# A change to a kernel

A Trainium2 kernel in Tile. Each change is traced through the code before it is run; then its result is given, and at the end why.

## The inputs

From the reference program:

~~~python
D_MODEL = 1024
BATCH = 1
SEQ = 1024
DEPTH = 1
D_INNER = 2 * D_MODEL
D_ATTN = D_INNER // 2
D_SSM = D_INNER - D_ATTN
SB_HEAD_DIM = 64
SB_HEADS = D_ATTN // SB_HEAD_DIM
SSM_HEAD_DIM = 64
SSM_HEADS = D_SSM // SSM_HEAD_DIM
SSM_GROUPS = 2
SSM_STATE = 128
CONV_WIDTH = 4
SSD_CHUNK = 128
Q_BLOCK = 128
NORM_EPS = 1e-6
D_XBC = D_SSM + 2 * SSM_GROUPS * SSM_STATE
D_PROJ = 4 * D_ATTN + D_XBC + SSM_HEADS + D_SSM
DT_MIN = 1e-3
DT_MAX = 1e-1
kernel_name = "hybrid_stickbreak_ssd_layer"
_drawn_inputs = setup_inputs
def setup_inputs(seed: int = 0) -> dict:
    key = jax.random.key(seed)
    ks = jax.random.split(key, 16)
    f = jnp.float32
    nrm = jax.random.normal
    x = nrm(ks[0], (BATCH, SEQ, D_MODEL), f)
    c = nrm(ks[1], (BATCH, D_MODEL), f)
    w_ada = nrm(ks[2], (DEPTH, D_MODEL, 3 * D_MODEL), f) * D_MODEL ** -0.5
    b_ada = 0.02 * nrm(ks[3], (DEPTH, 3 * D_MODEL), f)
    norm_in_gain = 1.0 + 0.1 * nrm(ks[4], (DEPTH, D_MODEL), f)
    w_in = nrm(ks[5], (DEPTH, D_MODEL, D_PROJ), f) * D_MODEL ** -0.5
    conv_w = nrm(ks[6], (DEPTH, CONV_WIDTH, D_XBC), f) * CONV_WIDTH ** -0.5
    conv_b = 0.02 * nrm(ks[7], (DEPTH, D_XBC), f)
    dt0 = jnp.exp(jax.random.uniform(ks[8], (DEPTH, SSM_HEADS), f, math.log(DT_MIN), math.log(DT_MAX)))
    dt_bias = dt0 + jnp.log(-jnp.expm1(-dt0))
    a_log = jnp.log(jax.random.uniform(ks[9], (DEPTH, SSM_HEADS), f, 1.0, 16.0))
    d_skip = 1.0 + 0.1 * nrm(ks[10], (DEPTH, SSM_HEADS), f)
    sb_norm_gain = 1.0 + 0.1 * nrm(ks[11], (DEPTH, D_ATTN), f)
    ssm_norm_gain = 1.0 + 0.1 * nrm(ks[12], (DEPTH, D_SSM), f)
    w_out = nrm(ks[13], (DEPTH, D_INNER, D_MODEL), f) * D_INNER ** -0.5
    norm_f_gain = 1.0 + 0.1 * nrm(ks[14], (D_MODEL,), f)
    return {"x": x, "c": c, "w_ada": w_ada, "b_ada": b_ada, "norm_in_gain": norm_in_gain,
            "w_in": w_in, "conv_w": conv_w, "conv_b": conv_b, "dt_bias": dt_bias,
            "a_log": a_log, "d_skip": d_skip, "sb_norm_gain": sb_norm_gain,
            "ssm_norm_gain": ssm_norm_gain, "w_out": w_out, "norm_f_gain": norm_f_gain}
def setup_inputs(seed=0):
    import zlib
    import numpy as np
    out = dict(_drawn_inputs(seed))
    spreads = {}
    factors = {'conv_b': 7.982, 'd_skip': 4.35}
    for name, (base, spread) in spreads.items():
        noise = np.random.default_rng([zlib.crc32(name.encode()), seed]).standard_normal(out[name].shape)
        drawn = base * np.exp(spread * noise) if base else spread * noise
        out[name] = jnp.asarray(drawn.astype(out[name].dtype))
    for name, factor in factors.items():
        out[name] = (out[name] * factor).astype(out[name].dtype)
    return out
~~~

## The kernel

This version passes the check below. Lines that stand in the diff are not repeated here, as marked.

~~~python
from contextlib import ExitStack
import concourse.bass as bass
import concourse.tile as tile
from concourse import mybir
from concourse.masks import make_identity
from concourse._compat import with_exitstack
F32 = mybir.dt.float32
F32R = mybir.dt.float32r
AF = mybir.ActivationFunctionType
ALU = mybir.AluOpType
AX = mybir.AxisListType
P = 128
S = 1024
D = 1024
KT = 8
TB = 8
HALF = 512
DP = 6672
EPS = 1e-6
C_Q, C_K, C_V, C_Z, C_XBC, C_DT, C_ZS = 0, 1024, 2048, 3072, 4096, 5632, 5648
@with_exitstack
def hybrid_layer_kernel(
    ctx: ExitStack,
    tc: tile.TileContext,
    x: bass.AP,
    c: bass.AP,
    w_ada: bass.AP,
    b_ada: bass.AP,
    norm_in_gain: bass.AP,
    w_in: bass.AP,
    conv_w: bass.AP,
    conv_b: bass.AP,
    dt_bias: bass.AP,
    a_log: bass.AP,
    d_skip: bass.AP,
    sb_norm_gain: bass.AP,
    ssm_norm_gain: bass.AP,
    w_out: bass.AP,
    norm_f_gain: bass.AP,
    out: bass.AP,
):
    nc = tc.nc
    V, A, G, T, SP = nc.vector, nc.scalar, nc.gpsimd, nc.tensor, nc.sync
    cp = ctx.enter_context(tc.tile_pool(name="cp", bufs=1))
    hp = ctx.enter_context(tc.tile_pool(name="hp", bufs=1))
    wp = ctx.enter_context(tc.tile_pool(name="wp", bufs=2))
    sp = ctx.enter_context(tc.tile_pool(name="sp", bufs=2))
    dr = ctx.enter_context(tc.tile_pool(name="dr", bufs=1, space=bass.MemoryType.DRAM))
    pj = ctx.enter_context(tc.tile_pool(name="pj", bufs=3, space=bass.MemoryType.PSUM))
    pz = ctx.enter_context(tc.tile_pool(name="pz", bufs=2, space=bass.MemoryType.PSUM))
    pt = ctx.enter_context(tc.tile_pool(name="pt", bufs=2, space=bass.MemoryType.PSUM))
    pv = ctx.enter_context(tc.tile_pool(name="pv", bufs=1, space=bass.MemoryType.PSUM))
    uid = [0]
    def mk(pool, tag, shape, dtype=F32, bufs=None):
        uid[0] += 1
        kw = {} if bufs is None else {"bufs": bufs}
        return pool.tile(shape, dtype, tag=tag, name=f"{tag}_{uid[0]}", **kw)
    def const(name, shape, dtype=F32):
        return cp.tile(shape, dtype, tag=name, name=name)
    def big(dtype=F32):
# ... lines 61 to 79 stand in the diff
    A.dma_start(rows[8:24, :], b_ada[:, 0:2048].rearrange("o (k p) -> (o k) p", p=P))
    A.dma_start(rows[24:32, :], norm_in_gain.rearrange("o (k p) -> (o k) p", p=P))
    A.dma_start(rows[32:80, :], conv_w.rearrange("o t (k p) -> (o t k) p", p=P))
    A.dma_start(rows[80:92, :], conv_b.rearrange("o (k p) -> (o k) p", p=P))
    A.dma_start(rows[92:100, :], sb_norm_gain.rearrange("o (k p) -> (o k) p", p=P))
    A.dma_start(rows[100:108, :], ssm_norm_gain.rearrange("o (k p) -> (o k) p", p=P))
    dsk = const("dsk", [8, 2])
    A.dma_start(dsk, d_skip.rearrange("o (k e) -> (o k) e", e=2))
    dsk_rows = const("dsk_rows", [8, P])
    V.tensor_copy(dsk_rows.rearrange("k (e r) -> k e r", e=2),
                  dsk.unsqueeze(2).broadcast_to([8, 2, 64]))
    dtb = const("dtb", [P, 16])
# ... lines 92 to 97 stand in the diff
    V.tensor_copy(cols, pr[:, :P])
    pr = bank(pv, "pv")
    T.transpose(pr[:, :8], dsk_rows, ident[0:8, 0:8])
    dcol = const("dcol", [P, 8])
    V.tensor_copy(dcol, pr[:, :8])
    cw = const("cw", [P, 60])
    V.tensor_scalar_mul(cw, cols[:, 32:92], 0.5)
    cact = const("cact", [P, 8])
    A.activation(cact, cols[:, 0:8], AF.Tanh, scale=0.5)
    V.scalar_tensor_tensor(cact, cact, 1.0, cols[:, 0:8], op0=ALU.add, op1=ALU.mult)
    V.tensor_scalar_mul(cact, cact, 0.5)
# ... lines 109 to 114 stand in the diff
    for i in range(TB):
# ... lines 116 to 121 stand in the diff
        A.activation(rstd[:, i:i + 1], ssq[:, i:i + 1], AF.Sqrt, scale=1.0 / D, bias=eps_t[:, 0:1])
        V.reciprocal(rstd[:, i:i + 1], rstd[:, i:i + 1])
# ... lines 124 to 138 stand in the diff
        V.tensor_scalar(gsc[:, k:k + 1], gsc[:, k:k + 1], 1.0, cols[:, 24 + k:25 + k],
                        op0=ALU.add, op1=ALU.mult)
        hh = hp.tile([P, S], F32R, tag=f"hh{k}", name=f"hh{k}")
        hl = hp.tile([P, S], F32R, tag=f"hl{k}", name=f"hl{k}")
        hf = mk(sp, "at", [P, S], bufs=2)
        for hb in range(2):
            ptt = bank(pt, "pt")
            for q in range(4):
                i = hb * 4 + q
                T.transpose(ptt[:, q * P:(q + 1) * P], xt[i][:, k * P:(k + 1) * P], ident)
# ... lines 149 to 212 stand in the diff
    den = tmp3[:, 1, :]
    V.tensor_scalar_add(den, ex, 2.0)
    V.reciprocal(den, den)
    V.tensor_tensor(ex, ex, den, op=ALU.mult)
    usq = den
    V.tensor_tensor(usq, ex, ex, op=ALU.mult)
    ser = tmp3[:, 2, :]
    NT = 10
    V.tensor_scalar(ser, usq, 1.0 / (2 * NT + 1), 1.0 / (2 * NT - 1), op0=ALU.mult, op1=ALU.add)
    for n in range(NT - 2, -1, -1):
        V.tensor_tensor(ser, ser, usq, op=ALU.mult)
        V.tensor_scalar_add(ser, ser, 1.0 / (2 * n + 1))
    V.tensor_tensor(ser, ser, ex, op=ALU.mult)
    dt_t = const("dt_t", [P, TB, 16])
# ... lines 227 to 233 stand in the diff
    T.matmul(pr[:, 0:P], tri, ldf, start=True, stop=True)
    T.matmul(pr[:, P:2 * P], trigt, ldf, start=True, stop=True)
    T.matmul(pr[:, 2 * P:3 * P], ldf, tri, start=True, stop=True)
    acum = const("acum", [P, TB, 16])
    V.tensor_copy(acum.rearrange("p i h -> p (i h)"), pr[:, 0:P])
    dte = const("dte", [P, TB, 16])
    A.activation(dte.rearrange("p i h -> p (i h)"), pr[:, P:2 * P], AF.Exp)
    acT = mk(sp, "cbm", [P, 2, P], bufs=2)[:, 0, :]
# ... lines 242 to 273 stand in the diff
            ts_ = slice(ch * P, (ch + 1) * P)
            abc = mk(sp, "be", [P, 8, P], bufs=3)
            r0 = ch * 16 + 8 * g
            A.dma_start(abc, acT_d[r0:r0 + 8, :].unsqueeze(0).broadcast_to([P, 8, P]))
            m = mk(sp, "at", [P, 8, P], bufs=2)
            for h in range(8):
                V.tensor_scalar(m[:, h, :], abc[:, h, :], acum[:, ch, 8 * g + h:8 * g + h + 1], 0.0,
                                op0=ALU.subtract, op1=ALU.min)
            A.activation(m, m, AF.Exp)
            A.activation(abc, abc, AF.Exp)
            cd = mk(sp, "cd", [P, 8], bufs=2)
            V.tensor_copy(cd, abc[:, :, P - 1])
            pc = bank(pt, "pt")
            T.matmul(pc[:, 0:P], Bt[:, ts_], Ct[:, ts_], start=True, stop=True)
            T.transpose(pc[:, P:2 * P], Bt[:, ts_], ident)
            cbm = mk(sp, "cbm", [P, 2, P], bufs=2)
            V.tensor_tensor(cbm[:, 0, :], pc[:, 0:P], tri, op=ALU.mult)
            V.tensor_copy(cbm[:, 1, :], pc[:, P:2 * P])
            V.tensor_tensor(m, m, cbm[:, 0:1, :].broadcast_to([P, 8, P]), op=ALU.mult)
            px = bank(pt, "pt")
            for j in range(4):
                T.transpose(px[:, j * P:(j + 1) * P], xs[4 * g + j][:, ts_], ident)
            xd = mk(sp, "yo", [P, 2, 8, 64], bufs=2)
            V.tensor_tensor(xd[:, 0], px.rearrange("p (h r) -> p h r", r=64),
                            dt_t[:, ch, hs].unsqueeze(2).broadcast_to([P, 8, 64]), op=ALU.mult)
            py = bank(pz, "pz")
            if ch > 0:
                G.tensor_tensor(abc, abc, Ct[:, ts_].unsqueeze(1).broadcast_to([P, 8, P]), op=ALU.mult)
            for j in range(4):
                for e in range(2):
                    h = 2 * j + e
                    po = py[64 * e:64 * e + 64, j * P:(j + 1) * P]
                    T.matmul(po, xd[:, 0, h, :], m[:, h, :], start=True, stop=(ch == 0))
                if ch > 0:
                    for e in range(2):
                        h = 2 * j + e
                        po = py[64 * e:64 * e + 64, j * P:(j + 1) * P]
                        T.matmul(po, st[:, h, :], abc[:, h, :], start=False, stop=True)
            for j in range(4):
                jj = 4 * g + j
                V.scalar_tensor_tensor(xs[jj][:, ts_], xs[jj][:, ts_], dcol[:, jj:jj + 1],
                                       py[:, j * P:(j + 1) * P], op0=ALU.mult, op1=ALU.add)
            if ch < TB - 1:
                G.tensor_tensor(xd[:, 1], xd[:, 0],
                                dte[:, ch, hs].unsqueeze(2).broadcast_to([P, 8, 64]), op=ALU.mult)
                pst = bank(pv, "pv")
                T.matmul(pst, cbm[:, 1, :], xd[:, 1].rearrange("p h r -> p (h r)"), start=True, stop=True)
                nst = mk(sp, "st", [P, 8, 64], bufs=2)
                psv = pst.rearrange("p (h r) -> p h r", r=64)
                if ch == 0:
                    V.tensor_copy(nst, psv)
                else:
# ... lines 326 to 333 stand in the diff
            A.activation(th[:, sl], ps[b], AF.Tanh, scale=0.5)
            V.scalar_tensor_tensor(th[:, sl], th[:, sl], 1.0, ps[b], op0=ALU.add, op1=ALU.mult)
        V.tensor_tensor(xs[j], xs[j], th, op=ALU.mult)
        SP.dma_start(u_d[j], xs[j])
        if j == 0:
            A.activation(sq_s, xs[j], AF.Square)
        else:
# ... lines 341 to 350 stand in the diff
            T.matmul(pr_[:, i:i + 1], sq[:, i * P:(i + 1) * P], ones[:, 0:1], start=True, stop=True)
        r = const(name, [P, TB])
# ... lines 353 to 369 stand in the diff
            sl = slice(b * HALF, (b + 1) * HALF)
            for e in range(2):
                lo, hi = 64 * e, 64 * e + 64
                ol, oh = 64 * (1 - e), 64 * (1 - e) + 64
# ... lines 374 to 380 stand in the diff
        for b in range(2):
            sl = slice(b * HALF, (b + 1) * HALF)
            for e in range(2):
# ... lines 384 to 440 stand in the diff
            else:
                sq = mk(sp, "th", [P, S], bufs=1)
                A.activation(sq[:, sl], pav, AF.Square)
# ... lines 444 to 490 stand in the diff
            for n, (y, w) in enumerate(((yh, w_h[k]), (yh, w_l[k]), (yl, w_h[k]))):
# ... lines 492 to 526 stand in the diff
        A.activation(sq, r, AF.Square, accum_out=fs[:, i:i + 1])
        A.activation(fs[:, i:i + 1], fs[:, i:i + 1], AF.Sqrt, scale=1.0 / D, bias=eps_t[:, 0:1])
        V.reciprocal(fs[:, i:i + 1], fs[:, i:i + 1])
        V.scalar_tensor_tensor(r, r, fs[:, i:i + 1], gf_b, op0=ALU.mult, op1=ALU.mult)
        SP.dma_start(out[0, i * P:(i + 1) * P, :], r)
_INS = ["x", "c", "w_ada", "b_ada", "norm_in_gain", "w_in", "conv_w", "conv_b", "dt_bias", "a_log",
        "d_skip", "sb_norm_gain", "ssm_norm_gain", "w_out", "norm_f_gain"]
_OUTS = [((1, S, D), "float32")]
def kernel(**inputs):
    import numpy as _np
    import concourse.bacc as _bacc
    import concourse.tile as _tile
    from concourse import mybir as _mybir
    from concourse.bass_utils import run_bass_kernel_spmd as _run
    nc = _bacc.Bacc("TRN2", target_bir_lowering=False, num_devices=1)
    arrays, args = {}, []
    for name in _INS:
        a = _np.ascontiguousarray(inputs[name])
        arrays[f"in_{name}_dram"] = a
        args.append(nc.dram_tensor(f"in_{name}_dram", a.shape, _mybir.dt.from_np(a.dtype), kind="ExternalInput").ap())
    for i, (shape, dtype) in enumerate(_OUTS):
        dt = _mybir.dt.from_np(_np.dtype(dtype))
        args.append(nc.dram_tensor(f"out_{i}_dram", shape, dt, kind="ExternalOutput").ap())
    with _tile.TileContext(nc) as tc:
        hybrid_layer_kernel(tc, *args)
    r = _run(nc, [arrays], core_ids=[0])
    got = tuple(r.results[0][f"out_{i}_dram"] for i in range(len(_OUTS)))
    return got[0]
~~~

## The check

Each version is built for the chip and then run in the instruction-level simulator with its race detector on. The run must end, and the outputs must be finite and agree with the reference within bounds. A version can fail by a data race, a semaphore race, a deadlock, NaN or inf, wrong values, a read of memory that it has not written, or a refusal by the build. The simulator fills memory that was never written with NaN and refuses most reads of bytes that still belong to an earlier tile. Tile gives a tile its slot at its first write; tiles of one tag take their slots in the order in which the code first writes them, while other ready work may be reordered; a deadlock over slots is found when the kernel is built.

## Change 1, to the kernel above

~~~diff
--- before.py
+++ after.py
@@ -61,19 +61,6 @@
         return mk(sp, "big", [P, S], dtype, bufs=8)
     def bank(pool, tag):
         return mk(pool, tag, [P, HALF])
-    ident = const("ident", [P, P])
-    make_identity(nc, ident)
-    ones = const("ones", [P, P])
-    G.memset(ones, 1.0)
-    tri = const("tri", [P, P])
-    G.affine_select(out=tri, in_=ones, compare_op=ALU.is_ge, fill=0.0, base=0,
-                    pattern=[[1, P]], channel_multiplier=-1)
-    trigt = const("trigt", [P, P])
-    G.affine_select(out=trigt, in_=ones, compare_op=ALU.is_gt, fill=0.0, base=0,
-                    pattern=[[-1, P]], channel_multiplier=1)
-    eps_t = const("eps_t", [P, 2])
-    G.memset(eps_t[:, 0:1], EPS)
-    G.memset(eps_t[:, 1:2], 4.0 * EPS)
     rows = mk(sp, "cbm", [P, 2, P], bufs=2)[:, 0, :]
     G.memset(rows, 0.0)
     A.dma_start(rows[0:8, :], c.rearrange("o (k p) -> (o k) p", p=P))
@@ -92,6 +79,19 @@
     A.dma_start(dtb, dt_bias.broadcast_to([P, 16]))
     alog = const("alog", [P, 16])
     A.dma_start(alog, a_log.broadcast_to([P, 16]))
+    ident = const("ident", [P, P])
+    make_identity(nc, ident)
+    ones = const("ones", [P, P])
+    G.memset(ones, 1.0)
+    tri = const("tri", [P, P])
+    G.affine_select(out=tri, in_=ones, compare_op=ALU.is_ge, fill=0.0, base=0,
+                    pattern=[[1, P]], channel_multiplier=-1)
+    trigt = mk(sp, "cbm", [P, 2, P], bufs=2)[:, 0, :]
+    G.affine_select(out=trigt, in_=ones, compare_op=ALU.is_gt, fill=0.0, base=0,
+                    pattern=[[-1, P]], channel_multiplier=1)
+    eps_t = const("eps_t", [P, 2])
+    G.memset(eps_t[:, 0:1], EPS)
+    G.memset(eps_t[:, 1:2], 4.0 * EPS)
     pr = bank(pv, "pv")
     T.transpose(pr[:, :P], rows, ident)
     cols = const("cols", [P, P])
@@ -109,6 +109,84 @@
     aneg = const("aneg", [P, 16])
     A.activation(aneg, alog, AF.Exp)
     V.tensor_scalar_mul(aneg, aneg, -1.0)
+    def run(gen):
+        for _ in gen:
+            pass
+    def chain(*gens):
+        for g_ in gens:
+            yield from g_
+    def weave(*parts):
+        live = [[g_, tot, 0.0] for g_, tot in parts]
+        while live:
+            it = min(live, key=lambda z: z[2] / z[1])
+            try:
+                it[2] += next(it[0])
+            except StopIteration:
+                live.remove(it)
+    h_hi, h_lo = [None] * KT, [None] * KT
+    def split_w(raw, hi_ap, lo_ap):
+        A.copy(hi_ap, raw)
+        G.tensor_tensor(lo_ap, raw, hi_ap.bitcast(F32), op=ALU.subtract)
+    def wtile(dtype, tag):
+        return mk(wp, tag, [P, S], dtype)
+    def load_f(col):
+        raw = wtile(F32, "raw")
+        SP.dma_start(raw[:, :KT * P].rearrange("p (k f) -> p k f", f=P),
+                     w_in[0][:, col:col + P].rearrange("(k p) f -> p k f", p=P))
+        return raw
+    def split_f(raw):
+        n = KT * P
+        whi, wlo = wtile(F32R, "whi"), wtile(F32R, "wlo")
+        split_w(raw[:, :n], whi[:, :n], wlo[:, :n])
+        return whi, wlo
+    def mm_f(ps, whi, wlo, k):
+        ws = slice(k * P, (k + 1) * P)
+        for n, (w, h) in enumerate(((whi, h_hi[k]), (whi, h_lo[k]), (wlo, h_hi[k]))):
+            for b in range(2):
+                T.matmul(ps[b], w[:, ws], h[:, b * HALF:(b + 1) * HALF],
+                         start=(k == 0 and n == 0), stop=(k == KT - 1 and n == 2))
+    def inproj_f(col, res):
+        whi, wlo = split_f(load_f(col))
+        ps = [bank(pj, "pj"), bank(pj, "pj")]
+        for k in range(KT):
+            mm_f(ps, whi, wlo, k)
+            yield 1.3
+        res.append(ps)
+    def inproj_v(vc, with_dt, v_tiles, dt_raw):
+        n = 272 if with_dt else 256
+        wts = {}
+        for k0, k1 in (((0, 3), (3, 6), (6, 8)) if with_dt else ((0, 4), (4, 8))):
+            nk = k1 - k0
+            if k0 < 6:
+                raw, whi, wlo = wtile(F32, "raw"), wtile(F32R, "whi"), wtile(F32R, "wlo")
+            else:
+                raw = mk(sp, "th", [P, S], bufs=1)
+                whi, wlo = mk(sp, "yo", [P, S], F32R, bufs=2), mk(sp, "yo", [P, S], F32R, bufs=2)
+            rv = raw[:, :nk * n].rearrange("p (k f) -> p k f", f=n)
+            rs = slice(k0 * P, k1 * P)
+            SP.dma_start(rv[:, :, :256], w_in[0][rs, C_V + vc * 256:C_V + (vc + 1) * 256]
+                         .rearrange("(k p) f -> p k f", p=P))
+            if with_dt:
+                SP.dma_start(rv[:, :, 256:272], w_in[0][rs, C_DT:C_DT + 16]
+                             .rearrange("(k p) f -> p k f", p=P))
+            split_w(raw[:, :nk * n], whi[:, :nk * n], wlo[:, :nk * n])
+            for k in range(k0, k1):
+                wts[k] = (whi, wlo, slice((k - k0) * n, (k - k0 + 1) * n))
+        for i in range(TB):
+            ps = bank(pj, "pj")
+            ts_ = slice(i * P, (i + 1) * P)
+            for k in range(KT):
+                whi, wlo, ws = wts[k]
+                T.matmul(ps[:, :n], h_hi[k][:, ts_], whi[:, ws], start=(k == 0), stop=False)
+                T.matmul(ps[:, :n], h_hi[k][:, ts_], wlo[:, ws], start=False, stop=False)
+                T.matmul(ps[:, :n], h_lo[k][:, ts_], whi[:, ws], start=False, stop=(k == KT - 1))
+            for j in range(2):
+                A.copy(v_tiles[j][:, i * P:(i + 1) * P], ps[:, j * P:(j + 1) * P])
+            if with_dt:
+                V.tensor_tensor(dt_raw[:, i, :], ps[:, 256:272], dtb, op=ALU.add)
+            yield 2.6
+    def v_alloc():
+        return [mk(sp, "v", [P, S], bufs=3) for _ in range(2)]
     xt = []
     ssq = const("ssq", [P, TB])
     rstd = const("rstd", [P, TB])
@@ -116,6 +194,25 @@
         t = big()
         SP.dma_start(t, x[0, i * P:(i + 1) * P, :])
         xt.append(t)
+    def aw_tile(k, s):
+        n = 2 * k + s
+        if n < 8:
+            tag = f"h{'hl'[s]}{7 - k}"
+            return hp.tile([P, KT, P], F32, tag=tag, name=f"aw{n}")
+        tag, bufs = (("bc", 4), ("be", 3), ("bc", 4), ("be", 3), ("bc", 4), ("be", 3), ("bc", 4), ("v", 3))[n - 8]
+        return mk(sp, tag, [P, KT, P], bufs=bufs)
+    aws = []
+    first = []
+    for k in range(KT):
+        pair = []
+        for s in range(2):
+            aw = aw_tile(k, s)
+            SP.dma_start(aw, w_ada[0][:, s * D + k * P:s * D + (k + 1) * P]
+                         .rearrange("(k p) f -> p k f", p=P))
+            pair.append(aw)
+        aws.append(pair)
+        if k < 2:
+            first.append(load_f(C_XBC + (10 if k == 0 else 8) * P))
     for i in range(TB):
         junk = mk(sp, "om", [P, 1028], bufs=2)
         A.activation(junk[:, :S], xt[i], AF.Square, accum_out=ssq[:, i:i + 1])
@@ -124,15 +221,14 @@
         V.tensor_scalar_mul(xt[i], xt[i], rstd[:, i:i + 1])
     shc = const("shc", [P, 8])
     gsc = const("gsc", [P, 8])
-    h_hi, h_lo = [], []
+    first = [split_f(r_) for r_ in first]
+    ps_c = [bank(pj, "pj"), bank(pj, "pj")]
+    ps_b = [bank(pj, "pj"), bank(pz, "pz")]
     for k in range(KT):
         pa = bank(pv, "pv")
         for s in range(2):
-            aw = mk(sp, "be", [P, KT, P], bufs=3)
-            SP.dma_start(aw, w_ada[0][:, s * D + k * P:s * D + (k + 1) * P]
-                         .rearrange("(k p) f -> p k f", p=P))
             for kk in range(KT):
-                T.matmul(pa[:, s:s + 1], aw[:, kk, :], cact[:, kk:kk + 1],
+                T.matmul(pa[:, s:s + 1], aws[k][s][:, kk, :], cact[:, kk:kk + 1],
                          start=(kk == 0), stop=(kk == KT - 1))
         V.tensor_tensor(shc[:, k:k + 1], pa[:, 0:1], cols[:, 8 + k:9 + k], op=ALU.add)
         V.tensor_tensor(gsc[:, k:k + 1], pa[:, 1:2], cols[:, 16 + k:17 + k], op=ALU.add)
@@ -149,64 +245,50 @@
             sl = slice(hb * HALF, (hb + 1) * HALF)
             A.activation(hf[:, sl], ptt, AF.Identity, scale=gsc[:, k:k + 1], bias=shc[:, k:k + 1])
         V.tensor_copy(hh, hf)
-        (V if k % 2 else G).tensor_tensor(hl, hf, hh.bitcast(F32), op=ALU.subtract)
-        h_hi.append(hh)
-        h_lo.append(hl)
-    def split_w(raw, hi_ap, lo_ap):
-        A.copy(hi_ap, raw)
-        G.tensor_tensor(lo_ap, raw, hi_ap.bitcast(F32), op=ALU.subtract)
-    def wtile(dtype, tag):
-        return mk(wp, tag, [P, 1088], dtype)
-    def inproj_f(col):
-        raw, whi, wlo = wtile(F32, "raw"), wtile(F32R, "whi"), wtile(F32R, "wlo")
-        n = KT * P
-        SP.dma_start(raw[:, :n].rearrange("p (k f) -> p k f", f=P),
-                     w_in[0][:, col:col + P].rearrange("(k p) f -> p k f", p=P))
-        split_w(raw[:, :n], whi[:, :n], wlo[:, :n])
-        ps = [bank(pj, "pj"), bank(pj, "pj")]
-        for k in range(KT):
-            ws = slice(k * P, (k + 1) * P)
-            for w, hs in ((whi, (h_hi[k], h_lo[k])), (wlo, (h_hi[k],))):
-                for hi_i, h in enumerate(hs):
-                    for b in range(2):
-                        T.matmul(ps[b], w[:, ws], h[:, b * HALF:(b + 1) * HALF],
-                                 start=(k == 0 and w is whi and hi_i == 0),
-                                 stop=(k == KT - 1 and w is wlo))
-        return ps
-    def inproj_v(vc, with_dt, v_tiles, dt_raw):
-        n = 272 if with_dt else 256
-        wts = []
-        for kh in range(2):
-            raw, whi, wlo = wtile(F32, "raw"), wtile(F32R, "whi"), wtile(F32R, "wlo")
-            rv = raw[:, :4 * n].rearrange("p (k f) -> p k f", f=n)
-            rs = slice(kh * HALF, (kh + 1) * HALF)
-            SP.dma_start(rv[:, :, :256], w_in[0][rs, C_V + vc * 256:C_V + (vc + 1) * 256]
-                         .rearrange("(k p) f -> p k f", p=P))
-            if with_dt:
-                SP.dma_start(rv[:, :, 256:272], w_in[0][rs, C_DT:C_DT + 16]
-                             .rearrange("(k p) f -> p k f", p=P))
-            split_w(raw[:, :4 * n], whi[:, :4 * n], wlo[:, :4 * n])
-            wts.append((whi, wlo))
-        for i in range(TB):
-            ps = bank(pj, "pj")
-            ts_ = slice(i * P, (i + 1) * P)
-            for k in range(KT):
-                whi, wlo = wts[k // 4]
-                ws = slice((k % 4) * n, (k % 4 + 1) * n)
-                T.matmul(ps[:, :n], h_hi[k][:, ts_], whi[:, ws], start=(k == 0), stop=False)
-                T.matmul(ps[:, :n], h_hi[k][:, ts_], wlo[:, ws], start=False, stop=False)
-                T.matmul(ps[:, :n], h_lo[k][:, ts_], whi[:, ws], start=False, stop=(k == KT - 1))
-            for j in range(2):
-                A.copy(v_tiles[j][:, i * P:(i + 1) * P], ps[:, j * P:(j + 1) * P])
-            if with_dt:
-                V.tensor_tensor(dt_raw[:, i, :], ps[:, 256:272], dtb, op=ALU.add)
-    def v_alloc():
-        return [mk(sp, "v", [P, S], bufs=3) for _ in range(2)]
+        V.tensor_tensor(hl, hf, hh.bitcast(F32), op=ALU.subtract)
+        h_hi[k], h_lo[k] = hh, hl
+        mm_f(ps_c, *first[0], k)
+        mm_f(ps_b, *first[1], k)
+    def conv_post(j, ps, dst):
+        u = mk(sp, "om", [P, 1028], bufs=2)
+        G.memset(u[:, 0:3], 0.0)
+        for b in range(2):
+            A.copy(u[:, 3 + b * HALF:3 + (b + 1) * HALF], ps[b])
+        V.tensor_scalar(dst, u[:, 3:3 + S], cw[:, 36 + j:37 + j], cw[:, 48 + j:49 + j],
+                        op0=ALU.mult, op1=ALU.add)
+        for tap in range(2, -1, -1):
+            V.scalar_tensor_tensor(dst, u[:, tap:tap + S], cw[:, 12 * tap + j:12 * tap + j + 1],
+                                   dst, op0=ALU.mult, op1=ALU.add)
+        th = mk(sp, "th", [P, S], bufs=1)
+        A.activation(th, dst, AF.Tanh)
+        V.scalar_tensor_tensor(dst, th, 1.0, dst, op0=ALU.add, op1=ALU.mult)
+    def conv_tile(j, dst):
+        res = []
+        yield from inproj_f(C_XBC + j * P, res)
+        conv_post(j, res[0], dst)
+    u_d = dr.tile([KT, P, S], F32, tag="u_d", name="u_d")
+    y_d = dr.tile([KT, P, S], F32, tag="y_d", name="y_d")
+    sq_s = mk(sp, "sq", [P, S], bufs=2)
+    xs = [None] * 8
+    Cg, Bg = [None, None], [None, None]
+    Cg[0] = mk(sp, "bc", [P, S], bufs=4)
+    Bg[0] = mk(sp, "bc", [P, S], bufs=4)
+    conv_post(10, ps_c, Cg[0])
+    conv_post(8, ps_b, Bg[0])
     v_cur = v_alloc()
-    dt_raw = const("dt_raw", [P, TB, 16])
-    inproj_v(0, True, v_cur, dt_raw)
+    tmp3 = mk(sp, "st", [P, 4, P], bufs=2)
+    dt_raw = tmp3[:, 3, :].rearrange("p (i h) -> p i h", h=16)
+    run(inproj_v(0, True, v_cur, dt_raw))
+    def xs_tiles(js):
+        for j in js:
+            xs[j] = big()
+            yield from conv_tile(j, xs[j])
+    def bc_tiles(g):
+        Cg[g] = mk(sp, "bc", [P, S], bufs=4)
+        yield from conv_tile(10 + g, Cg[g])
+        Bg[g] = mk(sp, "bc", [P, S], bufs=4)
+        yield from conv_tile(8 + g, Bg[g])
     dt_f = dt_raw.rearrange("p i h -> p (i h)")
-    tmp3 = mk(sp, "st", [P, 4, P], bufs=2)
     ex = tmp3[:, 0, :]
     V.scalar_tensor_tensor(ex, dt_f, -1.0, dt_f, op0=ALU.mult, op1=ALU.min)
     A.activation(ex, ex, AF.Exp)
@@ -227,7 +309,7 @@
     dt_tf = dt_t.rearrange("p i h -> p (i h)")
     V.tensor_scalar(dt_tf, dt_f, 0.0, None, op0=ALU.max)
     V.scalar_tensor_tensor(dt_tf, ser, 2.0, dt_tf, op0=ALU.mult, op1=ALU.add)
-    ld = const("ld", [P, TB, 16])
+    ld = tmp3[:, 1, :].rearrange("p (i h) -> p i h", h=16)
     ldf = ld.rearrange("p i h -> p (i h)")
     V.tensor_tensor(ld, dt_t, aneg.unsqueeze(1).broadcast_to([P, TB, 16]), op=ALU.mult)
     pr = bank(pt, "pt")
@@ -242,32 +324,9 @@
     V.tensor_copy(acT, pr[:, 2 * P:3 * P])
     acT_d = dr.tile([P, P], F32, tag="acT_d", name="acT_d")
     A.dma_start(acT_d, acT)
-    def conv_tile(j, dst):
-        ps = inproj_f(C_XBC + j * P)
-        u = mk(sp, "om", [P, 1028], bufs=2)
-        G.memset(u[:, 0:3], 0.0)
-        for b in range(2):
-            A.copy(u[:, 3 + b * HALF:3 + (b + 1) * HALF], ps[b])
-        V.tensor_scalar(dst, u[:, 3:3 + S], cw[:, 36 + j:37 + j], cw[:, 48 + j:49 + j],
-                        op0=ALU.mult, op1=ALU.add)
-        for tap in range(2, -1, -1):
-            V.scalar_tensor_tensor(dst, u[:, tap:tap + S], cw[:, 12 * tap + j:12 * tap + j + 1],
-                                   dst, op0=ALU.mult, op1=ALU.add)
-        th = mk(sp, "th", [P, S], bufs=1)
-        A.activation(th, dst, AF.Tanh)
-        V.scalar_tensor_tensor(dst, th, 1.0, dst, op0=ALU.add, op1=ALU.mult)
-    u_d = dr.tile([KT, P, S], F32, tag="u_d", name="u_d")
-    y_d = dr.tile([KT, P, S], F32, tag="y_d", name="y_d")
-    sq_s = mk(sp, "sq", [P, S], bufs=1)
-    xs = [None] * 8
+    run(xs_tiles(range(0, 4)))
     def ssd_group(g):
-        Ct = mk(sp, "bc", [P, S], bufs=4)
-        Bt = mk(sp, "bc", [P, S], bufs=4)
-        conv_tile(10 + g, Ct)
-        conv_tile(8 + g, Bt)
-        for j in range(4 * g, 4 * g + 4):
-            xs[j] = big()
-            conv_tile(j, xs[j])
+        Ct, Bt = Cg[g], Bg[g]
         st = None
         hs = slice(8 * g, 8 * g + 8)
         for ch in range(TB):
@@ -326,8 +385,11 @@
                     V.tensor_tensor(nst, st, cd.unsqueeze(2).broadcast_to([P, 8, 64]), op=ALU.mult)
                     V.tensor_tensor(nst, nst, psv, op=ALU.add)
                 st = nst
+            yield 3.4
     def gate_ssm(j):
-        ps = inproj_f(C_ZS + j * P)
+        res = []
+        yield from inproj_f(C_ZS + j * P, res)
+        ps = res[0]
         th = mk(sp, "th", [P, S], bufs=1)
         for b in range(2):
             sl = slice(b * HALF, (b + 1) * HALF)
@@ -341,10 +403,6 @@
             sq = mk(sp, "om", [P, 1028], bufs=2)
             A.activation(sq[:, :S], xs[j], AF.Square)
             G.tensor_tensor(sq_s, sq_s, sq[:, :S], op=ALU.add)
-    ssd_group(0)
-    ssd_group(1)
-    for j in range(8):
-        gate_ssm(j)
     def row_rstd(sq, eps_i, name):
         pr_ = bank(pt, "pt")
         for i in range(TB):
@@ -353,17 +411,18 @@
         A.activation(r, pr_[:, 0:TB], AF.Sqrt, scale=1.0 / D, bias=eps_t[:, eps_i:eps_i + 1])
         V.reciprocal(r, r)
         return r
-    r_s = row_rstd(sq_s, 1, "r_s")
-    sq_a = mk(sp, "sq", [P, S], bufs=1)
+    sq_a_box = []
     def chunks(w):
         if w <= 512:
             return [(0, max(w, 256))]
         if w == 640:
             return [(0, 384), (384, 256)]
         return [(0, 512), (512, w - 512)] if w != 768 else [(0, 512), (512, 256)]
-    def attn_pair(p, v_t):
+    def qkz(p, box):
         qs, k1 = [None, None], [None, None]
-        ps = inproj_f(C_Q + p * P)
+        res = []
+        yield from inproj_f(C_Q + p * P, res)
+        ps = res.pop()
         for e in range(2):
             qs[e] = big(F32R)
         for b in range(2):
@@ -374,7 +433,8 @@
                 A.copy(qs[e][lo:hi, sl], ps[b][lo:hi, :])
                 V.tensor_tensor(qs[e][ol:oh, sl], ps[b][lo:hi, :], qs[e][lo:hi, sl].bitcast(F32),
                                 op=ALU.subtract)
-        ps = inproj_f(C_K + p * P)
+        yield from inproj_f(C_K + p * P, res)
+        ps = res.pop()
         k2 = mk(sp, "bc", [P, S], F32R, bufs=4)
         for e in range(2):
             k1[e] = big(F32R)
@@ -384,57 +444,70 @@
                 lo, hi = 64 * e, 64 * e + 64
                 ol, oh = 64 * (1 - e), 64 * (1 - e) + 64
                 A.copy(k1[e][lo:hi, sl], ps[b][lo:hi, :])
-                A.copy(k1[e][ol:oh, sl], ps[b][lo:hi, :])
+                V.tensor_copy(k1[e][ol:oh, sl], ps[b][lo:hi, :])
                 V.tensor_tensor(k2[lo:hi, sl], ps[b][lo:hi, :], k1[e][lo:hi, sl].bitcast(F32),
                                 op=ALU.subtract)
-        ps = inproj_f(C_Z + p * P)
+        yield from inproj_f(C_Z + p * P, res)
+        ps = res.pop()
         zg = mk(sp, "bc", [P, S], bufs=4)
         for b in range(2):
             sl = slice(b * HALF, (b + 1) * HALF)
             A.activation(zg[:, sl], ps[b], AF.Tanh, scale=0.5)
             V.scalar_tensor_tensor(zg[:, sl], zg[:, sl], 1.0, ps[b], op0=ALU.add, op1=ALU.mult)
         V.tensor_scalar(zg, zg, cols[:, 92 + p:93 + p], 0.5, op0=ALU.mult, op1=ALU.mult)
+        box[p] = (qs, k1, k2, zg)
+    def attn_block(pav, qs, k1, k2, v_t, i, q):
+        W = (i + 1) * P
+        ats = []
+        for e in range(2):
+            lo, hi = 64 * e, 64 * e + 64
+            be = mk(sp, "be", [P, S], bufs=3)
+            om = mk(sp, "om", [P, 1028], bufs=2)
+            G.memset(om[:, W:W + 1], 1.0)
+            for (c0, cw_) in chunks(W):
+                pzt = bank(pz, "pz")
+                T.matmul(pzt[:, :cw_], qs[e][:, i * P:(i + 1) * P], k1[e][:, c0:c0 + cw_],
+                         start=True, stop=False)
+                T.matmul(pzt[:, :cw_], qs[e][lo:hi, i * P:(i + 1) * P], k2[lo:hi, c0:c0 + cw_],
+                         start=False, stop=True)
+                use = min(cw_, W - c0)
+                A.activation(be[:, c0:c0 + use], pzt[:, :use], AF.Sigmoid, scale=0.125)
+                A.activation(om[:, c0:c0 + use], pzt[:, :use], AF.Sigmoid, scale=-0.125)
+            G.affine_select(out=be[:, W - P:W], in_=be[:, W - P:W], compare_op=ALU.is_gt,
+                            fill=0.0, base=0, pattern=[[-1, P]], channel_multiplier=1)
+            G.affine_select(out=om[:, W - P:W], in_=om[:, W - P:W], compare_op=ALU.is_gt,
+                            fill=1.0, base=0, pattern=[[-1, P]], channel_multiplier=1)
+            omr = om[:, 0:W][:, ::-1]
+            V.tensor_tensor_scan(omr, omr, omr, 1.0, op0=ALU.mult, op1=ALU.bypass)
+            V.tensor_tensor(be[:, :W], be[:, :W], om[:, 1:W + 1], op=ALU.mult)
+            at = mk(sp, "at", [P, S], bufs=2)
+            for j0 in range(0, i + 1, 4):
+                j1 = min(i + 1, j0 + 4)
+                ptt = bank(pt, "pt")
+                for j in range(j0, j1):
+                    T.transpose(ptt[:, (j - j0) * P:(j - j0 + 1) * P], be[:, j * P:(j + 1) * P], ident)
+                if e == 0:
+                    A.copy(at[:, j0 * P:j1 * P], ptt[:, :(j1 - j0) * P])
+                else:
+                    V.tensor_copy(at[:, j0 * P:j1 * P], ptt[:, :(j1 - j0) * P])
+            ats.append(at)
+            yield 0.35 * (i + 1)
+        for j in range(i + 1):
+            for e in range(2):
+                T.matmul(pav[64 * e:64 * e + 64, q * P:(q + 1) * P],
+                         v_t[:, j * P + 64 * e:j * P + 64 * e + 64],
+                         ats[e][:, j * P:(j + 1) * P], start=(j == 0), stop=(j == i))
+        yield 0.001
+    def attn(p, box, v_t):
+        qs, k1, k2, zg = box.pop(p)
         yo = mk(sp, "yo", [P, S], bufs=2)
-        for hb in range(2):
+        if p == 0:
+            sq_a_box.append(mk(sp, "sq", [P, S], bufs=2))
+        sq_a = sq_a_box[0]
+        for hb in (1, 0):
             pav = bank(pv, "pv")
-            for q in range(4):
-                i = 4 * hb + q
-                W = (i + 1) * P
-                ats = []
-                for e in range(2):
-                    lo, hi = 64 * e, 64 * e + 64
-                    be = mk(sp, "be", [P, S], bufs=3)
-                    om = mk(sp, "om", [P, 1028], bufs=2)
-                    G.memset(om[:, W:W + 1], 1.0)
-                    for (c0, cw_) in chunks(W):
-                        pzt = bank(pz, "pz")
-                        T.matmul(pzt[:, :cw_], qs[e][:, i * P:(i + 1) * P], k1[e][:, c0:c0 + cw_],
-                                 start=True, stop=False)
-                        T.matmul(pzt[:, :cw_], qs[e][lo:hi, i * P:(i + 1) * P], k2[lo:hi, c0:c0 + cw_],
-                                 start=False, stop=True)
-                        use = min(cw_, W - c0)
-                        A.activation(be[:, c0:c0 + use], pzt[:, :use], AF.Sigmoid, scale=0.125)
-                        A.activation(om[:, c0:c0 + use], pzt[:, :use], AF.Sigmoid, scale=-0.125)
-                    G.affine_select(out=be[:, W - P:W], in_=be[:, W - P:W], compare_op=ALU.is_gt,
-                                    fill=0.0, base=0, pattern=[[-1, P]], channel_multiplier=1)
-                    G.affine_select(out=om[:, W - P:W], in_=om[:, W - P:W], compare_op=ALU.is_gt,
-                                    fill=1.0, base=0, pattern=[[-1, P]], channel_multiplier=1)
-                    omr = om[:, 0:W][:, ::-1]
-                    V.tensor_tensor_scan(omr, omr, omr, 1.0, op0=ALU.mult, op1=ALU.bypass)
-                    V.tensor_tensor(be[:, :W], be[:, :W], om[:, 1:W + 1], op=ALU.mult)
-                    at = mk(sp, "at", [P, S], bufs=2)
-                    for j0 in range(0, i + 1, 4):
-                        j1 = min(i + 1, j0 + 4)
-                        ptt = bank(pt, "pt")
-                        for j in range(j0, j1):
-                            T.transpose(ptt[:, (j - j0) * P:(j - j0 + 1) * P], be[:, j * P:(j + 1) * P], ident)
-                        A.copy(at[:, j0 * P:j1 * P], ptt[:, :(j1 - j0) * P])
-                    ats.append(at)
-                for j in range(i + 1):
-                    for e in range(2):
-                        T.matmul(pav[64 * e:64 * e + 64, q * P:(q + 1) * P],
-                                 v_t[:, j * P + 64 * e:j * P + 64 * e + 64],
-                                 ats[e][:, j * P:(j + 1) * P], start=(j == 0), stop=(j == i))
+            for q in (3, 2, 1, 0):
+                yield from attn_block(pav, qs, k1, k2, v_t, 4 * hb + q, q)
             sl = slice(hb * HALF, (hb + 1) * HALF)
             if p == 0:
                 A.activation(sq_a[:, sl], pav, AF.Square)
@@ -444,47 +517,46 @@
                 G.tensor_tensor(sq_a[:, sl], sq_a[:, sl], sq[:, sl], op=ALU.add)
             V.tensor_tensor(yo[:, sl], pav, zg[:, sl], op=ALU.mult)
         SP.dma_start(y_d[p], yo)
-    for p in range(8):
-        if p % 2 == 0 and p > 0:
-            v_cur = v_alloc()
-            inproj_v(p // 2, False, v_cur, None)
-        attn_pair(p, v_cur[p % 2])
-    gate_b = mk(sp, "v", [P, S], bufs=3)
-    gf_b = mk(sp, "v", [P, S], bufs=3)
-    SP.dma_start(gf_b, norm_f_gain.unsqueeze(0).broadcast_to([P, D]))
-    SP.dma_start(gate_b, b_ada[:, 2048:3072].broadcast_to([P, D]))
-    gacc = mk(sp, "th", [P, S], bufs=1)
-    for k in range(KT):
-        gw = mk(sp, "yo", [P, S], bufs=2)
-        SP.dma_start(gw, w_ada[0][k * P:(k + 1) * P, 2048:3072])
-        if k == 0:
-            V.tensor_scalar_mul(gacc, gw, cact[:, 0:1])
-        else:
-            V.scalar_tensor_tensor(gacc, gw, cact[:, k:k + 1], gacc, op0=ALU.mult, op1=ALU.add)
-    for b in range(2):
-        sl = slice(b * HALF, (b + 1) * HALF)
-        pg = bank(pt, "pt")
-        T.matmul(pg, ones, gacc[:, sl], start=True, stop=True)
-        V.tensor_tensor(gate_b[:, sl], pg, gate_b[:, sl], op=ALU.add)
-    r_a = row_rstd(sq_a, 0, "r_a")
-    t2_d = dr.tile([TB, P, D], F32, tag="t2_d", name="t2_d")
+    row = {}
+    def gate_row():
+        gate_b = mk(sp, "v", [P, S], bufs=3)
+        for k in range(KT):
+            gw = wtile(F32, "raw")
+            SP.dma_start(gw[:, :D], w_ada[0][k * P:(k + 1) * P, 2048:3072])
+            if k == 0:
+                V.tensor_scalar_mul(gate_b, gw[:, :D], cact[:, 0:1])
+            else:
+                V.scalar_tensor_tensor(gate_b, gw[:, :D], cact[:, k:k + 1], gate_b,
+                                       op0=ALU.mult, op1=ALU.add)
+            yield 0.3
+        gw = wtile(F32, "raw")
+        SP.dma_start(gw[0:1, :D], b_ada[:, 2048:3072])
+        V.tensor_tensor(gate_b[0:1, :], gate_b[0:1, :], gw[0:1, :D], op=ALU.add)
+        for b in range(2):
+            sl = slice(b * HALF, (b + 1) * HALF)
+            pg = bank(pj, "pj")
+            T.matmul(pg, ones, gate_b[:, sl], start=True, stop=True)
+            V.tensor_copy(gate_b[:, sl], pg)
+        yield 1.7
+        row["gate"] = gate_b
     def load_wout(base, hi_t, lo_t):
         for k in range(KT):
             raw = wtile(F32, "raw")
             SP.dma_start(raw[:, :D], w_out[0][base + k * P:base + (k + 1) * P, :])
-            split_w(raw[:, :D], hi_t[k], lo_t[k])
+            A.copy(hi_t[k], raw[:, :D])
+            (G if k % 2 else V).tensor_tensor(lo_t[k], raw[:, :D], hi_t[k].bitcast(F32), op=ALU.subtract)
     def load_y(src, i, gain):
-        yr = mk(sp, "be", [P, KT, P], bufs=3)
+        yr = mk(sp, "at", [P, KT, P], bufs=2) if gain is None else mk(sp, "big", [P, KT, P], bufs=8)
         SP.dma_start(yr, src[:, :, i * P:(i + 1) * P].rearrange("k p t -> p k t"))
         if gain is not None:
-            V.tensor_tensor(yr, yr, cols[:, gain:gain + 8].unsqueeze(2).broadcast_to([P, KT, P]), op=ALU.mult)
-        yh = mk(sp, "om", [P, 1028], F32R, bufs=2)[:, :S]
-        yl = mk(sp, "at", [P, S], F32R, bufs=2)
+            G.tensor_tensor(yr, yr, cols[:, gain:gain + 8].unsqueeze(2).broadcast_to([P, KT, P]), op=ALU.mult)
+        yh = wtile(F32R, "whi")[:, :S]
+        yl = wtile(F32R, "wlo")[:, :S]
         yf = yr.rearrange("p k t -> p (k t)")
         A.copy(yh, yf)
         V.tensor_tensor(yl, yf, yh.bitcast(F32), op=ALU.subtract)
         return yh, yl
-    def outproj(yh, yl, w_h, w_l):
+    def outproj(yh, yl, w_h, w_l, res):
         ps = [bank(pj, "pj"), bank(pj, "pj")]
         for k in range(KT):
             ks = slice(k * P, (k + 1) * P)
@@ -492,35 +564,66 @@
                 for b in range(2):
                     T.matmul(ps[b], y[:, ks], w[:, b * HALF:(b + 1) * HALF],
                              start=(k == 0 and n == 0), stop=(k == KT - 1 and n == 2))
-        return ps
-    wo_h = [hp.tile([P, S], F32R, tag=f"hh{k}", name=f"woh{k}") for k in range(KT)]
-    wo_l = [hp.tile([P, S], F32R, tag=f"hl{k}", name=f"wol{k}") for k in range(KT)]
-    load_wout(1024, wo_h, wo_l)
-    for i in range(TB):
-        yh, yl = load_y(u_d, i, 100)
-        ps = outproj(yh, yl, wo_h, wo_l)
-        xr = mk(sp, "bc", [P, S], bufs=4)
-        SP.dma_start(xr, x[0, i * P:(i + 1) * P, :])
-        t2 = mk(sp, "yo", [P, S], bufs=2)
-        for b in range(2):
-            sl = slice(b * HALF, (b + 1) * HALF)
-            V.scalar_tensor_tensor(t2[:, sl], ps[b], r_s[:, i:i + 1], gate_b[:, sl],
-                                   op0=ALU.mult, op1=ALU.mult)
-        G.tensor_tensor(t2, t2, xr, op=ALU.add)
-        SP.dma_start(t2_d[i], t2)
-    wa_h = [hp.tile([P, S], F32R, tag=f"hh{k}", name=f"wah{k}") for k in range(KT)]
-    wa_l = [hp.tile([P, S], F32R, tag=f"hl{k}", name=f"wal{k}") for k in range(KT)]
+            yield 1.3
+        res.append(ps)
+    t2_d = dr.tile([TB, P, D], F32, tag="t2_d", name="t2_d")
+    def out_ssm():
+        wo_h = [hp.tile([P, S], F32R, tag=f"hh{k}", name=f"woh{k}") for k in range(KT)]
+        wo_l = [hp.tile([P, S], F32R, tag=f"hl{k}", name=f"wol{k}") for k in range(KT)]
+        load_wout(1024, wo_h, wo_l)
+        for i in range(TB):
+            yh, yl = load_y(u_d, i, 100)
+            res = []
+            yield from outproj(yh, yl, wo_h, wo_l, res)
+            ps = res[0]
+            t2 = mk(sp, "bc", [P, S], bufs=4)
+            SP.dma_start(t2, x[0, i * P:(i + 1) * P, :])
+            t3 = mk(sp, "th", [P, S], bufs=1)
+            for b in range(2):
+                sl = slice(b * HALF, (b + 1) * HALF)
+                V.scalar_tensor_tensor(t3[:, sl], ps[b], r_s[:, i:i + 1], row["gate"][:, sl],
+                                       op0=ALU.mult, op1=ALU.mult)
+            G.tensor_tensor(t2, t2, t3, op=ALU.add)
+            SP.dma_start(t2_d[i], t2)
+    weave((ssd_group(0), 27.0), (chain(bc_tiles(1), xs_tiles(range(4, 8))), 62.0))
+    box = {}
+    weave((ssd_group(1), 27.0), (chain(*[gate_ssm(j) for j in range(4)], qkz(0, box)), 73.0))
+    weave((attn(0, box, v_cur[0]), 25.0), (chain(*[gate_ssm(j) for j in range(4, 8)], qkz(1, box)), 73.0))
+    r_s = row_rstd(sq_s, 1, "r_s")
+    for p in range(1, 8):
+        v_here = v_cur[p % 2]
+        parts = []
+        if p % 2 == 1 and p < 7:
+            v_cur = v_alloc()
+            parts.append(inproj_v((p + 1) // 2, False, v_cur, None))
+        if p < 7:
+            parts.append(qkz(p + 1, box))
+            tot = 31.0 * (1 + 0.66 * (len(parts) - 1))
+            if p == 6:
+                parts.append(gate_row())
+                tot += 4.0
+            weave((attn(p, box, v_here), 25.0), (chain(*parts), tot))
+        else:
+            weave((attn(p, box, v_here), 25.0), (out_ssm(), 83.0))
+    r_a = row_rstd(sq_a_box[0], 0, "r_a")
+    gf_b = mk(sp, "v", [P, S], bufs=3)
+    SP.dma_start(gf_b, norm_f_gain.unsqueeze(0).broadcast_to([P, D]))
+    slots = [("big", 8)] * 8 + [("bc", 4)] * 4 + [("be", 3)] * 3 + [("v", 3)]
+    wa = [mk(sp, t_, [P, S], F32R, bufs=n_) for t_, n_ in slots]
+    wa_h, wa_l = wa[0::2], wa[1::2]
     load_wout(0, wa_h, wa_l)
     fs = const("fs", [P, TB])
     for i in range(TB):
         yh, yl = load_y(y_d, i, None)
-        ps = outproj(yh, yl, wa_h, wa_l)
-        t2 = mk(sp, "bc", [P, S], bufs=4)
+        res = []
+        run(outproj(yh, yl, wa_h, wa_l, res))
+        ps = res[0]
+        t2 = mk(sp, "om", [P, 1028], bufs=2)[:, :S]
         SP.dma_start(t2, t2_d[i])
         r = mk(sp, "yo", [P, S], bufs=2)
         for b in range(2):
             sl = slice(b * HALF, (b + 1) * HALF)
-            V.scalar_tensor_tensor(r[:, sl], ps[b], r_a[:, i:i + 1], gate_b[:, sl],
+            V.scalar_tensor_tensor(r[:, sl], ps[b], r_a[:, i:i + 1], row["gate"][:, sl],
                                    op0=ALU.mult, op1=ALU.mult)
         V.tensor_tensor(r, r, t2, op=ALU.add)
         sq = mk(sp, "th", [P, S], bufs=1)
~~~

### Trace

1. The hunks, in order.
- Hunks 1–2: constants move below `alog`; `trigt` goes to tag `cbm` (2 slots).
- Hunk 3: generators and `weave`; `wtile` shrinks from 1088 to 1024 columns; `inproj_v` with dt splits k as 3/3/2, the last part in `th` and `yo`.
- Hunk 4: 16 `aw` tiles prefetched into `hh7..hh4`, `hl7..hl4`, `bc`×4, `be`×3, `v`×1; two `raw` loads.
- Hunk 5: `ps_c` (`pj`,`pj`) and `ps_b` (`pj`,`pz`) open across the k loop.
- Hunk 6: `mm_f` per k; `conv_post`; `sq` gets 2 slots; `dt_raw` is `tmp3[:, 3]`.
- Hunk 7: `ld` is `tmp3[:, 1]`.
- Hunks 8–11: ssd, gate and qkz become generators.
- Hunk 12: one `k1` copy moves to VectorE; attention runs blocks 7 down to 0.
- Hunks 13–14: `gate_row`, `out_ssm`, the weave schedule, `wa` in `big`/`bc`/`be`/`v`.

2. `cbm`: do three early tiles block on two slots? `rows` takes one, `trigt` the other. `acT` needs `rows` gone; its shown reader is the early `T.transpose(pr[:, :P], rows, ident)`. `trigt` ends at its single matmul, before any ssd `cbm`. `ident`, `ones` and `eps_t` are still written above their first shown readers.

3. `aw` in `hp` (1 slot per tag): k=0 takes `hh7`/`hl7`, k=3 takes `hh4`/`hl4`. Tile `hh4` is written in trip k=4 and `aw6` is last read in trip k=3; `hh7` follows trip 0. For n=8..15 the counts 4, 3, 1 fit `bc` 4, `be` 3, `v` 3. All are 4096 B. No cycle.

4. Early projection: `first[0]` loads column block 10, `mm_f(ps_c, *first[0], k)` accumulates it, `conv_post(10, ps_c, Cg[0])` consumes it; block 8 goes through `ps_b` to `Bg[0]`. `start` holds only at k=0, n=0 per bank. The four banks are three `pj` and one `pz`, separate from `pa` (`pv`) and `ptt` (`pt`). `h_hi[k]` is set on the line before `mm_f` reads it.

5. `inproj_v(0, True)`: 3×272 = 816 and 2×272 = 544 columns fit 1024. Rows are 0:384, 384:768, 768:1024; `wts[7]` slices 272:544. The two `whi`/`wlo` pairs wait for `first`, released at k=7; the third pair fills `yo`, unused until ssd. Without dt, 4×256 = 1024 fits exactly.

6. `tmp3`: `dt_raw[:, i, :]` is written for i=0..7, all 128 columns, before `ex` reads it. `ld` overwrites row 1 (`usq`), last read in the series loop above it. `nst` at ch=0 takes the second `st` slot; at ch=1 it needs `tmp3`, whose last readers are the three `ldf` matmuls, long before.

7. `big` (8): `xs0..7` replace `xt`. In weave 2 the chain runs `gate_ssm(0..3)` before `qkz(0)`, so four slots free before four are taken. Weave 3 does the same with `xs4..7` and `qkz(1)`; `ssd_group(1)` ended in weave 2. For p=1..6 the live set is 4+4. At p=7 four slots remain for `yr`. `wa` takes all eight afterwards, and `load_y(y_d, i, None)` uses `at` instead.

8. `bc` (4): `Cg0,Bg0,Cg1,Bg1` in weave 1; `k2`,`zg` of p=0 replace group 0; of p=1, group 1. At p=7 two slots serve `t2`. The last loop's `t2` sits in `om`, so `wa` may hold all four, and nothing there asks for `be`.

9. `v` (3): at p=1 `v_here = v_cur[p % 2]` is bound before `v_alloc()`; live are the old second tile and two new ones. p=3 and p=5 repeat this. At p=6 both tiles of vc=3 plus `gate_b` make three. At the end `gate_b`, `gf_b` and the last `wa` make three.

10. Tiles held across a yield: could the partner stream need the same tag? Attention holds two `at`, `pav` (`pv`) and `yo`; the partners use `pj`, `raw`/`whi`/`wlo`, `big`, `bc`, `v`, and `th`/`om` with no yield between write and last read. ssd yields only at the end of a chunk, holding `st`. `wo_h`/`wo_l` need the `h` tiles, last read by `qkz(7)` at p=6. `sq_s` and `sq_a` now overlap and have two slots.

11. Reversed attention order in `pav`: the Trainium skill, "PSUM — Partial Sum Buffer", states that a first matmul clears the written-bits, not the data, of its bank on the quadrants it writes. Group q=3 finishes j=0..7 with no yield inside before q=2 starts, and e=0/e=1 use partitions 0–63 and 64–127. Finished columns keep their data until `Square` reads the bank.

12. New operands. `V.tensor_copy(k1[e][ol:oh, sl], ps[b][lo:hi, :])` has one PSUM input and an SBUF output; its VectorE neighbours have one PSUM and one SBUF input, so none has two SBUF inputs in different quadrants. ScalarE reads the same bank of the same tile, a pair Tile serializes. `G.tensor_tensor(yr, …)` and `G` in `load_wout` touch SBUF only.

13. `gate_row`: reached through `if p < 7` and `if p == 6`. `row["gate"]` is set on the generator's last resume, inside that weave, before `out_ssm` at p=7. The bias is added on partition 0 only and `T.matmul(pg, ones, gate_b[:, sl])` sums partitions, so it counts once. `gw[0:1, :D]` is both the written and the read range. `r_s` is formed after weave 3, when `sq_s` holds j=0..7. `t2 = x + t3` equals the old sum. `u_d`, `y_d` and `t2_d` are pool tiles, written in program order before their loads. The removed blocks held no hand-written waits.

14. Space per partition, at 32 B padding. `hp` 16×4096 = 65536; `wp` 6×4096 = 24576. `sp`: `big` 32768, `cbm` 2048, `om` 2×4128 = 8256, `at` 8192, `be` 12288, `bc` 16384, `v` 12288, `st` 4096, `th` 4096, `sq` 8192, `yo` 8192, `cd` 64, together 116864. `cp`: 8×512 + 256 + 3×64 + 11×32 = 4896. Total 211872 B. The Trainium skill, "SBUF — State Buffer", gives about 208 KiB = 212992 B usable; the page marks the figure as approximate. The margin is about 1000 B. Growth is +4096 − 1536 − 1536 = +1024 B. PSUM stays at 3+2+2+1 = 8 banks.

15. Weighing. No tag exceeds its slots, every moved read has a writer, and the arithmetic is unchanged. The tightest point is SBUF space, about 1000 B under an approximate limit; a refusal by the build is the first alternative, a slot deadlock the second. The riskiest new access is `qkz(0)` taking `big` slots while `xs4..7` are live, closed by `chain(*[gate_ssm(j) for j in range(4)], qkz(0, box))`. The version is expected to pass.

Verdict before the run: it passes the check (chance of passing: 70 in 100).

### Result

The version passed the check.

## Why change 1 passed

A near version deadlocked:

~~~text
DeadlockException: Deadlock detected!
Tile sq_381_2964 (needed by I-3606, InstActivation from kernel.py::508) is waiting for a slot of tag 'sq' of pool 'sp' (bufs=1); all of that tag's slots are held by sq_70_631.
Tile pv_479_3608 (needed by I-3693, InstMatmult from kernel.py::492) is waiting for a slot of tag 'pv' of pool 'pv' (bufs=1); all of that tag's slots are held by pv_382_2965.
Tile at_493_3715 (needed by I-3720, InstTensorCopy from kernel.py::485) is waiting for a slot of tag 'at' of pool 'sp' (bufs=2); all of that tag's slots are held by at_483_3623, at_488_3668.
[cut]
~~~

From that version to this one (the hunks that bear on the fault; 7 others are left out):

~~~diff
--- before.py
+++ after.py
@@ -264,5 +269,5 @@
     u_d = dr.tile([KT, P, S], F32, tag="u_d", name="u_d")
     y_d = dr.tile([KT, P, S], F32, tag="y_d", name="y_d")
-    sq_s = mk(sp, "sq", [P, S], bufs=1)
+    sq_s = mk(sp, "sq", [P, S], bufs=2)
     xs = [None] * 8
     Cg, Bg = [None, None], [None, None]
@@ -498,5 +503,5 @@
         yo = mk(sp, "yo", [P, S], bufs=2)
         if p == 0:
-            sq_a_box.append(mk(sp, "sq", [P, S], bufs=1))
+            sq_a_box.append(mk(sp, "sq", [P, S], bufs=2))
         sq_a = sq_a_box[0]
         for hb in (1, 0):
~~~

The tag on which the near version failed is `sq`. In `weave((attn(0, box, v_cur[0]), 25.0), …)` attention writes `sq_a` after hb=1. `sq_s` is still live then, because its last reader, `r_s = row_rstd(sq_s, 1, "r_s")`, now stands after that weave. The old kernel called it before creating `sq_a`, so one slot sufficed. Here `bufs=2` on both `mk(sp, "sq", [P, S], …)` lines holds both tiles.

The near version kept `bufs=1`, and its message gives the chain. `sq_381_2964` (the `Square` of `pav`, I-3606) waits for the slot held by `sq_70_631`, which is `sq_s`, the only other tile of tag `sq` in the printed code. That `Square` is a reader of `pv_382_2965`, so `pv_479_3608` gets no bank. The matmuls into it are what release `at_483_3623` and `at_488_3668`, so `at_493_3715` waits.

The message is cut there. The likely closing link is tag `pt`: the `pr_` of `row_rstd` is first written after the `ptt` tiles of hb=0, and those need `at` slots to drain.

The deciding rules come from the check's description: a tile gets its slot at its first write, and tiles of one tag are first written in code order. The lifetimes come from the code. That deadlock is found at build, so no program reaches a chip. The passing version on a chip: not run.

The trace in hindsight. Step 10 decided it: "`sq_s` and `sq_a` now overlap and have two slots". It gave that one line, and step 15 ranked `big` as riskiest, while the near run failed on `sq`.

Step 1 miscounts: "Hunks 8–11" are 8–12, "Hunk 12: one `k1` copy moves" is hunk 13, and "Hunks 13–14" are 14–15 of 15.

Step 14 recounts correctly: 211872 B, margin about 1000 B, growth 1024 B. It rested on an assumed 32 B padding and an approximate limit. The pass settles that the space fits and that no tag deadlocks at build.

To carry over. When a change interleaves two phases that shared a one-slot tag, find where the older tile's last reader now stands in code order. If it falls after the newer tile's first write, check that `bufs` covers both tiles or that the reader does not depend on work stalled behind that write.
